# A change to a kernel

A Trainium2 kernel in raw Bass. Each change is traced through the code before it is run; then its result is given, and at the end why.

## The inputs

From the reference program:

~~~python
D_MODEL = 1024
BATCH = 1
SEQ = 512
DEPTH = 2
RMS_EPS = 1e-6
ROPE_THETA = 500000.0
HEAD_DIM = 64
ROPE_DIMS = HEAD_DIM // 4
Q_BLOCK = 128
NEG_INF = -1e30
MLSTM_HEADS = 4
MLSTM_HEAD_DIM = D_MODEL // 2 // MLSTM_HEADS
MLSTM_W = MLSTM_HEADS * MLSTM_HEAD_DIM
MLSTM_CHUNK = 64
CONV_WIDTH = 4
DIFF_HEADS = 4
DIFF_HEAD_DIM = D_MODEL // 2 // DIFF_HEADS // 2
DIFF_W = DIFF_HEADS * 2 * DIFF_HEAD_DIM
NSA_HEADS = D_MODEL // HEAD_DIM
NSA_KV_HEADS = 4
NSA_HEAD_DIM = HEAD_DIM
NSA_Q_W = NSA_HEADS * NSA_HEAD_DIM
NSA_KV_W = NSA_KV_HEADS * NSA_HEAD_DIM
CMP_BLOCK = 32
CMP_STRIDE = 16
CMP_HIDDEN = 256
SEL_BLOCK = 64
N_SEL = 6
N_LOCAL = 2
WINDOW = 256
NSA_Q_BLOCK = 32
FORCE_SCORE = 1e4
FFN_HIDDEN = -(-8 * D_MODEL // (3 * 256)) * 256
EVEN_SPLITS = (2 * MLSTM_W, MLSTM_W, MLSTM_W, MLSTM_HEADS, MLSTM_HEADS, DIFF_W, DIFF_W, DIFF_W)
ODD_SPLITS = (NSA_Q_W,) + (NSA_KV_W,) * 6 + (3 * NSA_HEADS,)
kernel_name = "hybrid_mlstm_diffattn_nsa_swiglu"
~~~

The reference program's inputs, by name, type and shape:

~~~text
x: float32 [1, 512, 1024]
l0_mix_norm: float32 [1024]
l0_w_in: float32 [1024, 3592]
l0_conv_w: float32 [4, 1024]
l0_b_igate: float32 [4]
l0_b_fgate: float32 [4]
l0_mlstm_norm: float32 [4, 128]
l0_lam_q1: float32 [64]
l0_lam_k1: float32 [64]
l0_lam_q2: float32 [64]
l0_lam_k2: float32 [64]
l0_diff_norm: float32 [4, 128]
l0_w_out: float32 [1024, 1024]
l0_ffn_norm: float32 [1024]
l0_w_gate: float32 [1024, 2816]
l0_w_up: float32 [1024, 2816]
l0_w_down: float32 [2816, 1024]
l1_mix_norm: float32 [1024]
l1_w_in: float32 [1024, 2608]
l1_cmp_pos_k: float32 [32, 64]
l1_cmp_w1_k: float32 [2048, 256]
l1_cmp_w2_k: float32 [256, 64]
l1_cmp_pos_v: float32 [32, 64]
l1_cmp_w1_v: float32 [2048, 256]
l1_cmp_w2_v: float32 [256, 64]
l1_b_gate: float32 [16, 3]
l1_w_out: float32 [1024, 1024]
l1_ffn_norm: float32 [1024]
l1_w_gate: float32 [1024, 2816]
l1_w_up: float32 [1024, 2816]
l1_w_down: float32 [2816, 1024]
final_norm: float32 [1024]
~~~

## The kernel

This version passes the check below. Parts that the changes do not touch are left out, as marked.

~~~python
from contextlib import ExitStack
import concourse.bass as bass
from concourse import mybir
ALU = mybir.AluOpType
ACT = mybir.ActivationFunctionType
AX = mybir.AxisListType
F32 = mybir.dt.float32
F32R = mybir.dt.float32r
P = 128
D = 1024
T = 512
KT = D // P
TT = T // P
# ... lines 14 to 17 left out
BIG = 1e30
GROUPS, HEADS, HD = 4, 16, 64
# ... lines 20 to 27 left out
RAW, SPL = 4, 2
ABANKS = 4
C_CONV, C_MLN, C_DFN, C_POSK, C_POSV, PROWS = 40, 72, 76, 80, 96, 112
GAIN = [0, 8, 16, 24, 32]
K_IDENT, K_ONES, K_ROPEC, K_ROPES, K_CAUSAL, K_WIN = 0, 128, 256, 768, 1280, 1792
# ... lines 33 to 47 left out
    col = np.arange(P)
# ... lines 49 to 68 left out
def run(name, count, first=0):
    return [(name, first + j) for j in range(count)]
# ... lines 71 to 79 left out
AT = {unit: u for u, unit in enumerate(UNIT_LIST)}
FIRST = {name: AT[name, 0] for name, _ in UNIT_LIST}
HALVED = [u + 1 for u, (name, _) in enumerate(UNIT_LIST) if name in ("C1K", "C1V") and UNIT_LIST[u + 1][0] != "VSW"]
# ... lines 83 to 89 left out
TILES = ([("X", b) for b in range(8)] + [("PAR", 0)]
         + [("VD", i) for i in range(4)] + [("IF", 0)] + [("VM", i) for i in range(4)]
         + [unit for unit in L0_UNITS if unit[0] in ("QD", "KD", "QK", "O")]
         + [("WO0", m) for m in range(8)] + [("UP0", t) for t in range(2 * HT)] + [("DN0", m) for m in range(8)]
# ... lines 94 to 100 stand in the diff
DECAY_AT = (9, 15, 19, 23)
def block_at(i):
    return i * (i + 1) // 2 * P
def plan_banks():
    bank, used, nxt, turn = {}, [0] * 8, 0, 0
    for kind, k in TILES:
        if kind in ("DN0", "DN1"):
            b, nxt = k % 2, 2
        elif kind in ("UP0", "UP1"):
            b, nxt = k % ABANKS, 0
        elif kind == "IF":
            b = 6
        elif kind == "X":
            b = 6 + k % 2
        elif kind == "PAR":
            b, nxt = 5, nxt + 1
        elif (kind, k) == ("QD", 0):
            b = 7
        elif kind in ("QD", "KD", "QK", "O"):
# ... lines 120 to 127 stand in the diff
            b, nxt = nxt % ABANKS, nxt + 1
        bank[kind, k] = (b, used[b])
# ... lines 130 to 134 left out
NSETS = TT * 2 * HEADS
# ... lines 136 to 142 left out
def set_of(n):
    batch = n // 8
    return *SET_ORDER[batch // 2], 8 * (batch % 2) + n % 8
def set_tiles(i, win):
# ... lines 147 to 176 stand in the diff
def tile_at(m, it=0, step=2):
    return slice(m * T, (m + 1) * T) if isinstance(it, int) else bass.ds(it * (step * T) + m * T, T)
def trunk(nc, A, consts, out):
    with ExitStack() as ctx:
        at = [(nc.sbuf_base + 31) // 32 * 32]
        def place(name, width, dt=F32, offset=None):
            o = at[0] if offset is None else offset
            if offset is None:
                at[0] += (4 * width + 31) // 32 * 32
            return nc.alloc_sbuf_tensor_at(name, [P, width], dt, offset=o)[:, :]
        sems = {}
        def S(name):
            if name not in sems:
                sems[name] = ctx.enter_context(nc.semaphore(name))
            return sems[name]
# ... lines 192 to 194 left out
        y_at = at[0]
# ... lines 196 to 218 left out
        nmx = place("neg_max", 16)
        rsum = place("row_sum", 16)
# ... lines 221 to 226 left out
        def row(name, first, rows, dt=F32):
# ... lines 228 to 255 left out
        qrot = row("q_rot", 8, 8)
# ... lines 257 to 263 left out
        sr = [row(f"score{s}", r, 1) for s, r in enumerate((6, 41, 7, 40, 36, 37, 38, 39))]
        eT = [place(f"probs_T{s}", 8 * T, F32, y_at + 4 * 8 * T * s) for s in range(2)]
        osum = [row(f"branch_sums{s}", 42 + s, 1) for s in range(2)]
# ... lines 267 to 273 left out
        abank = [ctx.enter_context(nc.psum_tensor(f"acc{b}", [P, T], F32)) for b in range(ABANKS)]
        aux = ctx.enter_context(nc.psum_tensor("aux", [P, 4, T], F32))
        ident = kc[:, K_IDENT:K_IDENT + P]
        ones = kc[:, K_ONES:K_ONES + P]
# ... lines 278 to 283 stand in the diff
            return (qk if k < 4 else qd)[:, (k % 4) * T:(k % 4 + 1) * T]
        def step(n):
# ... lines 286 to 302 left out
        def ps(tile):
            b = BANK[tile][0]
            return abank[b] if b < ABANKS else aux[:, b - ABANKS, :]
        def col(m, n=P):
            return slice(m * n, (m + 1) * n)
        def tcol(m):
            return slice(m * T, (m + 1) * T)
        def bank_free(tile):
            return S(f"bank_free{BANK[tile][0]}")
        def wait_bank(eng, tile, it=0, per=0):
            n = BANK[tile][1]
            if n:
                eng.wait_ge(bank_free(tile), n + it * per)
        def wait_taken(eng, tile, it=0, per=0):
            eng.wait_ge(bank_free(tile), BANK[tile][1] + 1 + it * per)
# ... lines 318 to 321 left out
        def load(eng, u, view, src, it=0, per=0):
            if u >= RAW:
                eng.wait_ge(S("split_low"), u - RAW + 1 + it * per)
            eng.dma_start(view, src).then_inc(S(f"raw_in{u % RAW}"), 16)
        def if_columns(w, side):
            return w[:, 0:KT * P].rearrange("p (k s g h) -> p k s g h", s=2, g=2, h=32)[:, :, side, :, 0:4]
        def split_high(act, u, it=0, per=0):
# ... lines 329 to 332 left out
            if u in HALVED:
# ... lines 334 to 337 left out
                act.activation(wh[u % SPL][:, w // 2:w], raw[u % RAW][:, w // 2:w], ACT.Copy)\
# ... lines 339 to 342 left out
            dst, src = wh[u % SPL][:, 0:w], raw[u % RAW][:, 0:w]
            if u == FIRST["IF"]:
                dst, src = if_columns(wh[u % SPL], 0), src.rearrange("p (k g h) -> p k g h", g=2, h=4)
            act.activation(dst, src, ACT.Copy).then_inc(S("split_high"), 1)
        def split_low(dve, u, it=0, per=0):
# ... lines 348 to 359 left out
            dst, src, high = wl[u % SPL][:, 0:w], raw[u % RAW][:, 0:w], wh[u % SPL][:, 0:w]
            if u == FIRST["IF"]:
                dst, high = if_columns(wh[u % SPL], 1), if_columns(wh[u % SPL], 0)
                src = src.rearrange("p (k g h) -> p k g h", g=2, h=4)
# ... lines 364 to 369 stand in the diff
            eng.wait_ge(S("s_turned"), n + count)
            b = n // 8
# ... lines 372 to 378 stand in the diff
                eng.tensor_copy(dst, src).then_inc(S("probs_by_dve"), 1)
        def wait_probs(eng, t):
            eng.wait_ge(S("probs_by_act" if on_act(t) else "probs_by_dve"), taken_before(t))
        block = ctx.enter_context(nc.Block())
        @block.sync
        def _(sp):
# ... lines 385 to 443 left out
        def _(pe):
# ... lines 445 to 835 left out
            def cmp_turn(i):
# ... lines 837 to 841 left out
                for g in range(GROUPS):
                    mm = pe.transpose(aux[:, 2, col(g)], tmp[i % 2][:, col(g)], ident)
                mm.then_inc(S("c_turned"), 1)
            def cmp_sum(i):
                pe.wait_ge(S("c_probsT"), i + 1)
                if i == 0:
                    pe.wait_ge(S("vcb"), 1)
                for g in range(GROUPS):
                    tile = ("OC", 2 * i + g // 2)
                    if g % 2 == 0:
                        wait_bank(pe, tile)
                    mm = pe.matmul(ps(tile)[:, col(g % 2, 256)], cT[i][:, col(g)], vcb[:, col(g, 256)],
                                   start=True, stop=True)
                    if g % 2:
                        mm.then_inc(S("c_sum"), 1)
            def set_scores(n):
                i, win, h = set_of(n)
# ... lines 859 to 865 stand in the diff
                else:
# ... lines 867 to 874 stand in the diff
            for j in range(4):
                token_unit(FIRST["VSW"] + j, [("VSW", i) for i in range(4)], j)
                if j == 0:
                    hidden_turn("C1V")
                    wait_taken(pe, ("GT", 0))
                    for i in range(TT):
                        mm = pe.transpose(aux[:, 2, 48 * i:48 * i + 48], gpre[:, col(i)], ident[0:48, 0:48])
                    mm.then_inc(S("gates_turned"), 1)
                    cmp_scores(2)
                elif j == 1:
                    pe.wait_ge(S("hidden_in"), 3)
                    for g in range(GROUPS):
                        for hc in range(2):
                            mm = pe.matmul(aux[:, 3, col(g, HD)], vhid[hc][:, col(g)], w2v[:, col(hc, HD)],
# ... lines 889 to 892 left out
                if j == 2:
                    pe.wait_ge(S("dup_done"), 4)
# ... lines 895 to 916 stand in the diff
                for g in range(2):
                    v = (keys.start // P + s) * T + 256 * win + (h // 4 + g) * HD
                    mm = pe.matmul(ps(("OB", b))[64 * g:64 * g + 64, :].rearrange("p (h q) -> p h q", q=P),
                                   vsw[:, v:v + HD], probs[:, 4 * g:4 * g + 4, col(s)],
                                   start=(s == 0), stop=(s == tiles - 1))
                if s == tiles - 1:
# ... lines 923 to 931 stand in the diff
                pe.wait_ge(S("o_added"), 8 if i >= 2 else 12 if i == 1 else 15 + half)
                if q < 4:
                    pe.wait_ge(S("s_max"), NSETS)
                else:
                    pe.wait_ge(S("mix_low"), MIXED + q - 3)
                for m in range(4):
# ... lines 938 to 963 stand in the diff
            for first, end in ((P, T), (0, P)):
                pe.wait_ge(S("mix_low"), MIXED + (6 if first else 8))
                for k in range(KT):
# ... lines 967 to 973 stand in the diff
                feature_unit(u + m, ("WO1", m), source=(oh, ol))
            ffn(1)
        @block.scalar
        def _(act):
            def norm_y(n, m, it=0):
                act.activation(yh[:, tile_at(m, it)], hT[:, tile_at(m, it)], ACT.Copy,
                               scale=par[:, gain_at(n, m, it)]).then_inc(S("y_high"), 1)
# ... lines 981 to 984 left out
            def norm_rows(n):
                act.wait_ge(S("norm_rows"), n + 1)
                act.activation(rinv, aux[:, 1, :], ACT.Copy).then_inc(S("rinv"), 1)
            def taken_scaled(dst, tile, i):
                act.activation(dst, ps(tile)[:, :], ACT.Copy, scale=rcol[:, i:i + 1]).then_inc(bank_free(tile), 1)
            for n, name in enumerate(("l0_mix_norm", "l0_ffn_norm", "l1_mix_norm", "l1_ffn_norm", "final_norm")):
# ... lines 991 to 1000 left out
            def rows_taken(i):
                b = 2 * i + 1
                act.wait_ge(S("x_turned"), b + 1)
                act.activation(hT.rearrange("p (m t) -> p m t", t=T)[:, 4:8, col(i)],
                               ps(("X", b))[:, :].rearrange("p (m t) -> p m t", t=P), ACT.Copy)\
                   .then_inc(bank_free(("X", b)), 1)
# ... lines 1007 to 1014 left out
            act.activation(wh[0][:, 0:T], raw[0][:, 0:T], ACT.Copy).then_inc(S("first_high"), 1)
            act.activation(wh[0][:, T:2 * T], raw[0][:, T:2 * T], ACT.Copy).then_inc(S("split_high"), 1)
# ... lines 1017 to 1038 left out
            def post(u):
                name, j = stage_of(u)
                if name in ("VM", "VD") and j == 3:
                    wait_unit(act, u)
                    for i in (0, 2):
                        act.activation(v_dst(name, i), ps((name, i))[:, :].rearrange("p (h n) -> p h n", n=P), ACT.Copy,
                                       scale=rcol[:, i:i + 1]).then_inc(bank_free((name, i)), 1)
                    if name == "VM":
                        act.wait_ge(S("negM_rows"), 4)
                        act.activation(nmb[:, tcol(3)], aux[:, 0, :], ACT.Copy).then_inc(S("negM_taken"), 1)
                elif name == "IF":
# ... lines 1050 to 1052 left out
                    act.activation(grow[0:4, 0:T], grow[0:4, 0:T], ACT.Exp, scale=-1.0).then_inc(S("f_soft"), 1)
                    act.wait_ge(S("f_soft"), 2)
                    act.activation(grow[0:4, 0:T], grow[0:4, 0:T], ACT.Ln, bias=1.0).then_inc(S("f_soft"), 1)
                elif name == "VM" and j == 1:
                    act.wait_ge(S("lam_sums"), 2)
                    act.activation(lame, lams, ACT.Exp).then_inc(S("lam_exps"), 1)
                elif name == "VM" and j == 2:
                    act.wait_ge(S("u_col"), 1)
                    act.activation(em2col, aux[:, 0, 16:32], ACT.Exp, scale=2.0).then_inc(S("exp_negm"), 1)
                    for h in range(3):
                        act.wait_ge(S("negM_rows"), h + 1)
                        act.activation(nmb[:, tcol(h)], aux[:, 1 + h, :], ACT.Copy).then_inc(S("negM_taken"), 1)
# ... lines 1065 to 1073 left out
                elif name in ("Q", "KS", "KW", "VC"):
                    if (name, j) == ("Q", 3):
                        act.wait_ge(S("hidden_turned"), 1)
                        act.activation(hid.rearrange("p (k g n) -> p k g n", k=2, n=CPAD)[:, :, :, 0:NCMP],
                                       aux[:, 3, 0:256].rearrange("p (k m) -> p k m", m=P)[:, :, 0:CCOLS]
                                       .rearrange("p k (g n) -> p k g n", n=NCMP), ACT.Copy).then_inc(S("hidden_in"), 1)
                    if (name, j) == ("Q", 4):
                        act.wait_ge(S("kc_product"), 1)
                        act.activation(kcd, ps(("KCD", 0))[:, 0:P], ACT.Copy).then_inc(bank_free(("KCD", 0)), 1)
# ... lines 1083 to 1126 left out
            def cmp_take(i):
                act.wait_ge(S("c_turned"), i + 1)
                act.activation(cT[i], aux[:, 2, :], ACT.Copy).then_inc(S("c_probsT"), 1)
            def cmp_high(e):
# ... lines 1131 to 1136 left out
                act.activation(kph[:, c * CCOLS:(c + 1) * CCOLS].rearrange("p (g n) -> p g n", n=NCMP),
                               cmp_view(v, c), ACT.Identity,
                               bias=par[:, C_POSK + e:C_POSK + e + 1]).then_inc(S("cmp_high"), 1)
# ... lines 1140 to 1150 left out
            def down_post(layer, m, it=0):
# ... lines 1152 to 1156 left out
                else:
                    act.activation(hg[:, tile_at(m, it)], hT[:, tile_at(m, it)], ACT.Copy,
                                   scale=par[:, gain_at(n, m, it)]).then_inc(S("gained"), 1)
# ... lines 1160 to 1181 left out
            def exponentials(n):
                m, h, i = step(n)
                w = (i + 1) * P
                for j in range(2):
                    s, c = 2 * (n % 4) + j, 2 * (n % 8) + j
                    act.wait_ge(S("d_max"), 2 * n + j + 1)
                    act.activation(sn[s][:, 0:w], sn[s][:, 0:w], ACT.Exp, scale=-1.0, bias=nmx[:, c:c + 1],
                                   accum_out=rsum[:, c:c + 1]).then_inc(S("d_exp"), 1)
            def decay_exp(h):
# ... lines 1191 to 1193 left out
                else:
                    d = decay[2][:, block_at(4):block_at(4) + block_at(3)]
                    act.activation(sn[3], sn[3], ACT.Exp).then_inc(S("m_exp_last"), 1)
                act.activation(d, d, ACT.Exp).then_inc(S("m_exp"), 1)
            def take_probs_T(n):
# ... lines 1199 to 1202 left out
                act.activation(pT[n % 2][:, 0:w], aux[:, 3, 0:w], ACT.Copy).then_inc(S("d_probsT"), 1)
            def head_square(n):
# ... lines 1205 to 1207 left out
                act.activation(osq, OUT[n % 2][:, 0:P], ACT.Square, scale=(P * EPS) ** -0.5,
                               accum_out=hss[:, n:n + 1]).then_inc(S("o_sq"), 1)
# ... lines 1210 to 1234 left out
            for s in range(SLOTS):
# ... lines 1236 to 1240 left out
                if name == "QK":
# ... lines 1242 to 1245 left out
                    act.activation(tmp[2 + q % 2][:, 0:T], tmp[q % 2][:, 3:3 + T], ACT.Copy,
                                   scale=par[:, C_CONV + 24 + j:C_CONV + 25 + j]).then_inc(S("conv_first"), 1)
# ... lines 1248 to 1276 left out
            def rows_high(q):
                i, half = TT - 1 - q // 2, q % 2
                act.wait_ge(S("rows_turned"), q + 1)
# ... lines 1280 to 1306 stand in the diff
            for u in range(FIRST["WO1"], FIRST["UP1"]):
                if u < FIRST["UP1"] - 1:
# ... lines 1309 to 1311 left out
            for h in range(2):
# ... lines 1313 to 1318 left out
                act.activation(hg[:, tokens], hT[:, tokens], ACT.Copy, scale=par[:, gain_at(4, 7)])\
                   .then_inc(S("half_gained"), 1)
                act.wait_ge(S("out_scale"), h + 1)
                for i in (2 * h, 2 * h + 1):
                    act.wait_ge(S("fin_high"), i + 1)
                    act.activation(orow[:, i * D + T:i * D + 2 * T], FIN[i][1][:, :], ACT.Copy,
                                   scale=rcol[:, i:i + 1]).then_inc(S("out_high"), 1)
        @block.vector
        def _(dve):
# ... lines 1328 to 1333 left out
            def mean_square(n):
                if n == 0:
                    dve.wait_ge(S("x_sq"), TT)
                    src = ssx
                else:
                    dve.wait_ge(S("norm_cols"), n)
                    src = aux[:, 0, 0:8].rearrange("p (i w) -> p i w", w=2)[:, :, 0]
                dve.tensor_scalar(msq, src, 1.0 / D, EPS, ALU.mult, ALU.add).then_inc(S("msq"), 1)
# ... lines 1342 to 1348 left out
            def rows_taken(i):
                b = 2 * i
                dve.wait_ge(S("x_turned"), b + 1)
                dve.tensor_copy(hT.rearrange("p (m t) -> p m t", t=T)[:, 0:4, col(i)],
                                ps(("X", b))[:, :].rearrange("p (m t) -> p m t", t=P)).then_inc(bank_free(("X", b)), 1)
# ... lines 1354 to 1388 left out
            dve.tensor_copy(par[:, 8:PROWS], ps(("PAR", 0))[:, 8:PROWS]).then_inc(bank_free(("PAR", 0)), 1)
# ... lines 1390 to 1410 left out
            def rope_swap(r, src):
                dve.stream_shuffle(tmp[2 + r % 2][:, 0:T], src, SWAP).then_inc(S("swapped"), 1)
            def rope_steps(r, src, dst, entries):
# ... lines 1414 to 1419 left out
                dve.tensor_tensor(a, src, ropec, ALU.mult).then_inc(s, 1)
# ... lines 1421 to 1435 left out
            def post(u):
# ... lines 1437 to 1439 left out
                elif name == "IF":
# ... lines 1441 to 1443 left out
                    dve.tensor_tensor(godd, ps(("IF", 0))[64:128, :], rinv[64:128, :], ALU.mult)\
                       .then_inc(bank_free(("IF", 0)), 1)
# ... lines 1446 to 1455 left out
                elif name in ("VM", "VD") and j == 3:
                    wait_unit(dve, u)
                    for i in (1, 3):
                        dve.tensor_scalar(v_dst(name, i), ps((name, i))[:, :].rearrange("p (h n) -> p h n", n=P),
                                          rcol[:, i:i + 1], None, ALU.mult).then_inc(bank_free((name, i)), 1)
# ... lines 1461 to 1536 left out
            def token_take(u, dst):
                name, _ = stage_of(u)
# ... lines 1539 to 1721 left out
            def head_low(k, turn, cols=slice(0, T)):
                h = k % 4
                r = slice(h * T + cols.start, h * T + cols.stop)
                dve.wait_ge(S("mix_high"), turn + 1)
                dve.tensor_tensor(mixl[k // 4][:, r], num(k)[:, cols], mixh[k // 4][:, r].bitcast(F32), ALU.subtract)\
                   .then_inc(S("mix_low"), 1)
            for s in range(SLOTS):
# ... lines 1729 to 1734 left out
                if name in ("QD", "KD"):
                    if s >= 2:
                        dve.wait_ge(S("rope_done"), 3 * (s - 1))
                    take(tmp[s % 2][:, 0:T], (name, j)).then_inc(bank_free((name, j)), 1)
# ... lines 1739 to 1742 left out
                elif name == "QK":
# ... lines 1744 to 1747 left out
                    take(tmp[q % 2][:, 3:3 + T], (name, j)).then_inc(bank_free((name, j)), 1)
                else:
                    take(so[:, tcol(j)], (name, j)).then_inc(bank_free((name, j)), 1)
# ... lines 1751 to 1790 left out
            def select_step(k):
                s = S("topk")
                ph, imp, score, rank, selb = tk[:, 0:128], tk[:, 128:160], tk[:, 160:192], tk[:, 192:224], tk[:, 224:256]
                gt, eq = tk[:, 256:512], tk[:, 512:768]
                j4 = ph.rearrange("p (b r) -> p b r", r=4)
                i8 = imp.rearrange("p (g j) -> p g j", j=8)[:, :, 1:8]
                s3 = score.rearrange("p (g j) -> p g j", j=8)
                other = s3.unsqueeze(2).to_broadcast([P, 4, 8, 8])
                own = s3.unsqueeze(3).to_broadcast([P, 4, 8, 8])
                if k:
                    dve.wait_ge(s, k)
                if k == 0:
                    dve.tensor_reduce(ph.rearrange("p (g n) -> p g n", n=CPAD),
                                      tmp[1][:, 0:T].rearrange("p (g h n) -> p g n h", h=4, n=CPAD), AX.X, ALU.add)\
                       .then_inc(s, 1)
                elif k == 1:
                    dve.tensor_reduce(imp, j4[:, :, 0:3], AX.X, ALU.add).then_inc(s, 1)
                elif k == 2:
                    dve.scalar_tensor_tensor(out=imp, in0=j4[:, :, 3], scalar=0.5, in1=imp, op0=ALU.mult, op1=ALU.add)\
                       .then_inc(s, 1)
                elif k == 3:
                    dve.scalar_tensor_tensor(out=i8, in0=ph.rearrange("p (g j r) -> p g j r", j=8, r=4)[:, :, 0:7, 3],
                                             scalar=0.5, in1=i8, op0=ALU.mult, op1=ALU.add).then_inc(s, 1)
                elif k == 4:
                    dve.tensor_tensor(s3, imp.rearrange("p (g j) -> p g j", j=8),
                                      kc[:, K_SA:K_SA + 8].unsqueeze(1).to_broadcast([P, 4, 8]), ALU.mult)\
                       .then_inc(s, 1)
                elif k == 5:
                    dve.tensor_tensor(s3, s3, kc[:, K_SB:K_SB + 8].unsqueeze(1).to_broadcast([P, 4, 8]), ALU.add)\
                       .then_inc(s, 1)
                elif k == 6:
                    dve.tensor_tensor(gt.rearrange("p (g j k) -> p g j k", j=8, k=8), other, own, ALU.is_gt)\
                       .then_inc(s, 1)
                elif k == 7:
                    dve.tensor_tensor(eq.rearrange("p (g j k) -> p g j k", j=8, k=8), other, own, ALU.is_equal)\
                       .then_inc(s, 1)
                elif k == 8:
                    dve.tensor_tensor(eq.rearrange("p (g m) -> p g m", m=64), eq.rearrange("p (g m) -> p g m", m=64),
                                      kc[:, K_KLT:K_KLT + 64].unsqueeze(1).to_broadcast([P, 4, 64]), ALU.mult)\
                       .then_inc(s, 1)
                elif k == 9:
                    dve.tensor_tensor(gt, gt, eq, ALU.add).then_inc(s, 1)
                elif k == 10:
                    dve.tensor_reduce(rank, gt.rearrange("p (b k) -> p b k", k=8), AX.X, ALU.add).then_inc(s, 1)
                else:
                    dve.tensor_scalar(selb, rank, NSEL - 0.5, -BIG, ALU.is_ge, ALU.mult).then_inc(s, 1)
            def cmp_out(i):
                dve.wait_ge(S("gates"), 1)
                for half in range(2):
                    tile = ("OC", 2 * i + half)
                    dve.wait_ge(S("c_sum"), 2 * i + half + 1)
                    g = gate_of(i, half, 0)
                    dve.tensor_tensor(oacc[:, i * D + half * T:i * D + (half + 1) * T].rearrange("p (h d) -> p h d", d=HD),
                                      ps(tile)[:, :].rearrange("p (h d) -> p h d", d=HD),
                                      g.unsqueeze(2).to_broadcast([P, 8, HD]), ALU.mult).then_inc(bank_free(tile), 1)
            def set_max(n):
# ... lines 1847 to 1854 stand in the diff
                    mask = kc[:, K_CAUSAL + T - w:K_CAUSAL + T]
                else:
# ... lines 1857 to 1886 stand in the diff
                dve.tensor_tensor(ol.rearrange("p (m t) -> p m t", t=T)[:, 4 * half:4 * half + 4, col(i)],
# ... lines 1888 to 1911 stand in the diff
            for u in range(FIRST["WO1"], FIRST["UP1"]):
                if u < FIRST["UP1"] - 1:
# ... lines 1914 to 1916 left out
            for h in range(2):
                tokens = slice(256 * h, 256 * h + 256)
                dve.wait_ge(S("half_done"), h + 1)
                dve.tensor_tensor(hT[:, 7 * T + 256 * h:7 * T + 256 * h + 256], ps(("DN1", 7 - h))[:, tokens],
# ... lines 1921 to 1931 left out
        def _(pool):
# ... lines 1933 to 1951 left out
            def rope(r, src, dst):
# ... lines 1953 to 1955 left out
                pool.tensor_tensor(a, src, ropec, ALU.mult).then_inc(s, 1)
# ... lines 1957 to 2045 left out
                                       selb[:, 8 * g:8 * g + 8].unsqueeze(2).to_broadcast([P, 8, 64]), ALU.add)\
                        .then_inc(S("topk"), 1)
            for b in range(NSETS // 8):
# ... lines 2049 to 2055 stand in the diff
                pool.tensor_tensor(o, o, tmp[b % 2][:, 0:T], ALU.add).then_inc(S("o_added"), 1)
            clear_sum(3)
# ... lines 2058 to 2069 left out
def kernel(**inputs):
# ... lines 2071 to 2076 left out
    for name in _INS:
        a = _np.ascontiguousarray(inputs[name])
        arrays[f"in_{name}_dram"] = a
        aps[name] = nc.dram_tensor(f"in_{name}_dram", a.shape, _mybir.dt.from_np(a.dtype), kind="ExternalInput").ap()
# ... lines 2081 to 2086 left out
~~~

## The check

Each version is built for the chip and then run in the instruction-level simulator with its race detector on. The run must end, and the outputs must be finite and agree with the reference within bounds. A version can fail by a data race, a semaphore race, a deadlock, NaN or inf, wrong values, a read of memory that it has not written, or a refusal by the build. The simulator fills memory that was never written with NaN and refuses most reads of bytes that still belong to an earlier tile.

## Change 1, to the kernel above

~~~diff
--- before.py
+++ after.py
@@ -94,7 +94,7 @@
          + [("KC", 0), ("KC", 1), ("VC", 0), ("VC", 1), ("KS", 0), ("KS", 1), ("KW", 0), ("KW", 1)]
          + [("Q", m) for m in range(5)] + [("KCD", 0), ("Q", 5), ("Q", 6), ("Q", 7), ("GT", 0)]
          + [("VSW", i) for i in range(4)]
-         + [("OC", k) for k in range(8)] + [(kind, k) for k in range(16) for kind in ("OB", "OT")]
+         + [("OC", k) for k in range(8)] + [("OB", k) for k in range(16)]
          + [("WO1", m) for m in range(8)] + [("UP1", t) for t in range(2 * HT)] + [("DN1", m) for m in range(8)])
 SLOTS = 20
 SLOT0 = AT["QD", 0]
@@ -120,8 +120,8 @@
             b, turn = turn, 1 - turn
         elif kind == "OC":
             b = k % 2
-        elif kind in ("OB", "OT"):
-            b = int(kind == "OT")
+        elif kind == "OB":
+            b = 0
         elif kind == "WO0":
             b = (1, 0, 2, 3)[k % 4]
         else:
@@ -147,30 +147,64 @@
     return min(i + 1, 3) if win else i + 1
 def set_keys(i, win):
     return slice((i + 1 - set_tiles(i, win)) * P, (i + 1) * P)
-def values_at(b):
-    return 8 * b + 12
-def sums_turned_at(b):
-    i, win, _ = set_of(8 * b)
-    return values_at(b) + 2 * set_tiles(i, win)
-ROWS_AT = (128, 128, 130, 130, 132, 132)
-def rows_at(n):
-    return [q for q, at in enumerate(ROWS_AT) if at == n]
-def batches_at(at, n):
-    return [b for b in range(NSETS // 8) if at(b) == n]
+BATCHES = NSETS // 8
+def batch_tiles(b):
+    return set_tiles(*set_of(8 * b)[0:2])
+ROUNDS = []
+for _b in range(BATCHES):
+    _step = 4 if batch_tiles(_b) >= 3 else 8
+    ROUNDS += [range(_n, _n + _step) for _n in range(8 * _b, 8 * _b + 8, _step)]
+LAST_ROUND = [max(k for k, sets in enumerate(ROUNDS) if sets[0] // 8 == b) for b in range(BATCHES)]
+def round_of(n):
+    return next(k for k, sets in enumerate(ROUNDS) if n in sets)
+def sets_in(k):
+    return ROUNDS[k] if 0 <= k < len(ROUNDS) else range(0)
+def score_bank(n):
+    sets = ROUNDS[round_of(n)]
+    r = n - sets[0]
+    return r if len(sets) == 4 else r // 4 * 2 + r % 2
+def score_column(n):
+    sets = ROUNDS[round_of(n)]
+    return 256 * ((n - sets[0]) // 2 % 2) if len(sets) == 8 else 0
+def scores_seen(n):
+    sets = ROUNDS[round_of(n)]
+    return n + 1 if len(sets) == 4 else n // 4 * 4 + 4
+def maxima_before(n):
+    k = round_of(n)
+    before = ROUNDS[k - 1]
+    return before[0] + len(before) // 2 * (1 + score_bank(n) // 2)
+def probs_column(n):
+    return 256 * (n // 8 % 2) if batch_tiles(n // 8) <= 2 else 0
+VALUE_STEPS = []
+for _b in range(BATCHES):
+    _w = batch_tiles(_b)
+    _first = 2 if _w >= 3 and _b < 7 else _w
+    VALUE_STEPS += [(LAST_ROUND[_b] + 2 + (s >= _first), _b, s) for s in range(_w)]
+def values_in(k):
+    return [(b, s) for at, b, s in VALUE_STEPS if at == k]
+def values_end(b):
+    return max(at for at, c, _ in VALUE_STEPS if c == b)
+def ended_in(k):
+    return [b for b in range(BATCHES) if values_end(b) == k]
+END_ROUND = values_end(BATCHES - 1) + 1
 TAKES = []
-for _n in range(0, NSETS, 2):
-    TAKES += [(_n, 2)] if set_tiles(*set_of(_n)[0:2]) <= 2 else [(_n, 1), (_n + 1, 1)]
+for _b in range(BATCHES):
+    _count = {1: 4, 2: 2}.get(batch_tiles(_b), 1)
+    TAKES += [(_n, _count) for _n in range(8 * _b, 8 * _b + 8, _count)]
 TAKE_OF = {first + k: t for t, (first, count) in enumerate(TAKES) for k in range(count)}
+def takes_in(k):
+    return [t for t, (first, _) in enumerate(TAKES) if first in sets_in(k)]
 def on_act(t):
-    return t % 3 == 0
+    return batch_tiles(TAKES[t][0] // 8) >= 2 and t % 2 == 0
 def taken_before(t):
     return sum(on_act(k) == on_act(t) for k in range(t + 1))
-def turn_bank(n):
-    return 2 + (n // 2 if TAKES[TAKE_OF[n]][1] == 2 else n) % 2
+TURNS = []
+for _k in range(END_ROUND + 1):
+    TURNS += [("probs", t) for t in takes_in(_k - 1)] + [("sums", b) for b in ended_in(_k - 1)]
+TURN_AT = {turn: p for p, turn in enumerate(TURNS)}
 def turn_column(n):
-    return n % 2 * set_tiles(*set_of(n)[0:2]) * P if TAKES[TAKE_OF[n]][1] == 2 else 0
-def taken_first(n):
-    return [max(TAKE_OF[m] for m in range(n) if turn_bank(m) == turn_bank(n) and TAKE_OF[m] < TAKE_OF[n])] if n >= 2 else []
+    first, _ = TAKES[TAKE_OF[n]]
+    return (n - first) * batch_tiles(n // 8) * P
 def gain_at(n, m, it=0):
     c = GAIN[n] + m
     return slice(c, c + 1) if isinstance(it, int) else bass.ds(it * 2 + c, 1)
@@ -278,6 +312,7 @@
         ropec, ropes = kc[:, K_ROPEC:K_ROPEC + T], kc[:, K_ROPES:K_ROPES + T]
         FIN = [[abank[2], abank[3]], [aux[:, 2, :], aux[:, 3, :]], [abank[1], aux[:, 1, :]], [abank[2], abank[3]]]
         SCORE = [aux[:, 0, :], aux[:, 1, :], abank[2][:, :], abank[3][:, :]]
+        TURN = [aux[:, 2, :], aux[:, 3, :], abank[1][:, :]]
         TR = abank[2][:, 0:P]
         OUT = [abank[3][:, :], aux[:, 2, :]]
         def num(k):
@@ -364,6 +399,14 @@
             dve.tensor_tensor(dst, src, high.bitcast(F32), ALU.subtract).then_inc(S("split_low"), 1)
         def cmp_view(v, c):
             return kvd[v].rearrange("p (g t) -> p g t", t=T)[:, :, 2 * c:2 * c + 16 * (NCMP - 1) + 1:16]
+        def turn_bank(turn):
+            return TURN[TURN_AT[turn] % 3]
+        def scores_at(n):
+            c, w = score_column(n), batch_tiles(n // 8) * P
+            return SCORE[score_bank(n)][:, c:c + w]
+        def probs_at(n):
+            c, w = probs_column(n), batch_tiles(n // 8) * P
+            return sr[n % 8][:, c:c + w]
         def take_probs(eng, t):
             n, count = TAKES[t]
             w = set_tiles(*set_of(n)[0:2]) * P
@@ -372,7 +415,7 @@
             if b >= 2:
                 eng.wait_ge(S("s_sum"), b - 1)
             dst = eT[b % 2].rearrange("p (h t) -> p h t", t=T)[:, n % 8:n % 8 + count, 0:w]
-            src = aux[:, turn_bank(n), 0:count * w].rearrange("p (h t) -> p h t", h=count)
+            src = turn_bank(("probs", t))[:, 0:count * w].rearrange("p (h t) -> p h t", h=count)
             if on_act(t):
                 eng.activation(dst, src, ACT.Copy).then_inc(S("probs_by_act"), 1)
             else:
@@ -859,7 +902,7 @@
                 keys = set_keys(i, win)
                 a = slice(64 * (h % 2), 64 * (h % 2) + 64)
                 if n >= 4:
-                    pe.wait_ge(S("s_max"), n // 2 * 2 - 2)
+                    pe.wait_ge(S("s_max"), maxima_before(n))
                 elif n >= 2:
                     for k in range(4):
                         wait_taken(pe, ("VSW", k))
@@ -867,8 +910,7 @@
                     pe.wait_ge(S("c_masked"), TT)
                 k = (kwd if win else ksd)[a, (h // 4) * T + keys.start:(h // 4) * T + keys.stop]
                 q = slice((h // 2) * T + i * P, (h // 2) * T + (i + 1) * P)
-                pe.matmul(SCORE[n % 4][:, 0:keys.stop - keys.start], qrot[a, q], k,
-                          start=True, stop=True).then_inc(S("s_scores"), 1)
+                pe.matmul(scores_at(n), qrot[a, q], k, start=True, stop=True).then_inc(S("s_scores"), 1)
             cmp_scores(0)
             hidden_unit("C1V", 3)
             cmp_scores(1)
@@ -895,22 +937,32 @@
                     pe.wait_ge(S("rope_done"), 60)
                     set_scores(0)
                     set_scores(1)
-            def set_turn(n):
-                i, win, h = set_of(n)
-                pe.wait_ge(S("s_exp"), n + 1)
-                if n == 0:
+            def wait_turn_bank(turn):
+                p = TURN_AT[turn]
+                if p < 2:
                     pe.wait_ge(S("c_probsT"), TT)
-                for t in taken_first(n):
-                    wait_probs(pe, t)
-                c = turn_column(n)
-                for s in range(set_tiles(i, win)):
-                    mm = pe.transpose(aux[:, turn_bank(n), c + s * P:c + (s + 1) * P], sr[n % 8][:, col(s)], ident)
-                mm.then_inc(S("s_turned"), 1)
+                elif p == 2:
+                    wait_taken(pe, ("OC", 7))
+                else:
+                    kind, k = TURNS[p - 3]
+                    if kind == "probs":
+                        wait_probs(pe, k)
+                    else:
+                        pe.wait_ge(S("sums_taken"), k + 1)
+            def take_turn(t):
+                first, count = TAKES[t]
+                wait_turn_bank(("probs", t))
+                for n in range(first, first + count):
+                    pe.wait_ge(S("s_exp"), n + 1)
+                    c, probs = turn_column(n), probs_at(n)
+                    for s in range(batch_tiles(n // 8)):
+                        mm = pe.transpose(turn_bank(("probs", t))[:, c + s * P:c + (s + 1) * P], probs[:, col(s)], ident)
+                    mm.then_inc(S("s_turned"), 1)
             def set_values(b, s):
                 i, win, h = set_of(8 * b)
                 keys, tiles = set_keys(i, win), set_tiles(i, win)
                 if s == 0:
-                    for t in range(TAKE_OF[8 * b + 7] - 2, TAKE_OF[8 * b + 7] + 1):
+                    for t in range(TAKE_OF[8 * b + 7] - 1, TAKE_OF[8 * b + 7] + 1):
                         wait_probs(pe, t)
                     wait_bank(pe, ("OB", b))
                 probs = eT[b % 2].rearrange("p (h t) -> p h t", t=T)
@@ -923,9 +975,9 @@
                     mm.then_inc(S("s_sum"), 1)
             def sums_turn(b):
                 wait_taken(pe, ("OB", b))
-                wait_bank(pe, ("OT", b))
+                wait_turn_bank(("sums", b))
                 for a in range(4):
-                    mm = pe.transpose(ps(("OT", b))[:, col(a)], osum[b % 2][:, col(a)], ident)
+                    mm = pe.transpose(turn_bank(("sums", b))[:, col(a)], osum[b % 2][:, col(a)], ident)
                 mm.then_inc(S("sums_turned"), 1)
             def rows_turn(q):
                 i, half = TT - 1 - q // 2, q % 2
@@ -938,26 +990,27 @@
                     f = i * D + (4 * half + m) * P
                     mm = pe.transpose(SCORE[q % 4][:, col(m)], oacc[:, f:f + P], ident)
                 mm.then_inc(S("rows_turned"), 1)
-            for n in range(0, sums_turned_at(NSETS // 8 - 1) + 2, 2):
-                if n == 6:
-                    cmp_sum(3)
-                if 2 <= n < NSETS:
+            cmp_sum(0)
+            set_scores(2)
+            set_scores(3)
+            cmp_sum(1)
+            cmp_sum(2)
+            cmp_sum(3)
+            for k in range(1, END_ROUND):
+                for n in sets_in(k):
                     set_scores(n)
-                    set_scores(n + 1)
-                if n < 6:
-                    cmp_sum(n // 2)
-                for m in (n - 4, n - 3):
-                    if 0 <= m < NSETS:
-                        set_turn(m)
-                for b in batches_at(sums_turned_at, n):
+                for t in takes_in(k - 1):
+                    take_turn(t)
+                for b in ended_in(k - 1):
                     sums_turn(b)
-                for b in range(NSETS // 8):
-                    s = (n - values_at(b)) // 2
-                    if 0 <= s < set_tiles(*set_of(8 * b)[0:2]):
-                        set_values(b, s)
-                for q in rows_at(n):
-                    rows_turn(q)
-            rows_turn(6)
+                if k == len(ROUNDS):
+                    for q in range(4):
+                        rows_turn(q)
+                if k == END_ROUND - 1:
+                    for q in range(4, 6):
+                        rows_turn(q)
+                for b, s in values_in(k):
+                    set_values(b, s)
             u = FIRST["WO1"]
             unit_split(u)
             wait_bank(pe, ("WO1", 0))
@@ -967,7 +1020,11 @@
                     f = slice(k * T + first, k * T + end)
                     mm = mm3(ps(("WO1", 0))[:, first:end], wh[u % SPL][:, col(k)], wl[u % SPL][:, col(k)],
                              oh[:, f], ol[:, f], k == 0, k == KT - 1)
-                    if first and k == 3:
+                    if first and k == 1:
+                        sums_turn(BATCHES - 1)
+                    if first and k == 2:
+                        rows_turn(6)
+                    if first and k == 6:
                         rows_turn(7)
             mm.then_inc(S("unit_done"), 1)
             for m in range(1, 8):
@@ -1280,27 +1337,32 @@
                 act.activation(oh.rearrange("p (m t) -> p m t", t=T)[:, 4 * half:4 * half + 4, col(i)],
                                SCORE[q % 4].rearrange("p (m t) -> p m t", t=P), ACT.Copy)\
                    .then_inc(S("mix_high"), 1)
-            for n in range(0, sums_turned_at(NSETS // 8 - 1) + 2, 2):
-                if n == 68:
+            def take_sums(b):
+                if b >= 2:
+                    act.wait_ge(S("sums_turned"), b - 1)
+                act.wait_ge(S("s_sum"), b + 1)
+                act.activation(osum[b % 2], ps(("OB", b))[:, :], ACT.Copy).then_inc(bank_free(("OB", b)), 1)
+            def set_exp(n):
+                b = n // 8
+                act.wait_ge(S("s_max"), n + 1)
+                if b >= 2 and n % 8 == 0:
+                    act.wait_ge(S("s_coef"), b - 1)
+                act.activation(probs_at(n), probs_at(n), ACT.Exp, scale=-1.0, bias=nmx[:, n % 16:n % 16 + 1],
+                               accum_out=rsum[:, n % 16:n % 16 + 1]).then_inc(S("s_exp"), 1)
+            for k in range(END_ROUND + 1):
+                if k == 17:
                     split_high(act, FIRST["WO1"] + 1)
-                for b in batches_at(sums_turned_at, n):
-                    if b >= 2:
-                        act.wait_ge(S("sums_turned"), b - 1)
-                    act.wait_ge(S("s_sum"), b + 1)
-                    act.activation(osum[b % 2], ps(("OB", b))[:, :], ACT.Copy).then_inc(bank_free(("OB", b)), 1)
-                for m in range(n, min(n + 2, NSETS)):
-                    i, win, h = set_of(m)
-                    w = set_tiles(i, win) * P
-                    act.wait_ge(S("s_max"), m + 1)
-                    if m >= 16 and m % 8 == 0:
-                        act.wait_ge(S("s_coef"), m // 8 - 1)
-                    act.activation(sr[m % 8][:, 0:w], sr[m % 8][:, 0:w], ACT.Exp, scale=-1.0,
-                                   bias=nmx[:, m % 16:m % 16 + 1], accum_out=rsum[:, m % 16:m % 16 + 1])\
-                       .then_inc(S("s_exp"), 1)
-                for t, (first, _count) in enumerate(TAKES):
-                    if first in (n - 4, n - 3) and on_act(t):
-                        take_probs(act, t)
-                for q in rows_at(n):
+                for b in ended_in(k - 1):
+                    take_sums(b)
+                sets, taken = sets_in(k), [t for t in takes_in(k - 1) if on_act(t)]
+                behind = (0, 1) if len(sets) == 4 else (1, 3)
+                for r, n in enumerate(sets):
+                    set_exp(n)
+                    if r in behind and taken:
+                        take_probs(act, taken.pop(0))
+                for t in taken:
+                    take_probs(act, t)
+                for q in range(4) if k == len(ROUNDS) else range(4, 6) if k == END_ROUND - 1 else ():
                     rows_high(q)
             for q in range(6, 8):
                 rows_high(q)
@@ -1847,8 +1909,8 @@
                 i, win, h = set_of(n)
                 w = set_tiles(i, win) * P
                 if n >= 8:
-                    dve.wait_ge(S("s_turned"), n - 7)
-                dve.wait_ge(S("s_scores"), n + 1)
+                    dve.wait_ge(S("s_turned"), n - 7 if probs_column(n) == 0 and n < 80 else n - 15)
+                dve.wait_ge(S("s_scores"), scores_seen(n))
                 if win:
                     mask = kc[:, K_WIN + 3 * P - w:K_WIN + 3 * P]
                 elif i < TT - 1:
@@ -1857,30 +1919,29 @@
                     mask = selm[:, tcol(h // 4)]
                     if h % 4 == 0:
                         dve.wait_ge(S("topk"), 16)
-                dve.tensor_tensor_reduce(sr[n % 8][:, 0:w], SCORE[n % 4][:, 0:w], mask, -(HD ** -0.5), BIG,
+                dve.tensor_tensor_reduce(probs_at(n), scores_at(n), mask, -(HD ** -0.5), BIG,
                                          ALU.add, ALU.min, nmx[:, n % 16:n % 16 + 1]).then_inc(S("s_max"), 1)
             def batch_coef(b):
                 i, win, h = set_of(8 * b)
                 c = 8 * (b % 2)
                 dve.wait_ge(S("s_exp"), 8 * b + 8)
                 if b >= 2:
-                    wait_taken(dve, ("OT", b - 2))
+                    dve.wait_ge(S("sums_taken"), b - 1)
                 dve.reciprocal(coef[:, c:c + 8], rsum[:, c:c + 8]).then_inc(S("s_recip"), 1)
                 dve.wait_ge(S("s_recip"), b + 1)
                 dve.tensor_tensor(coef[:, c:c + 8], coef[:, c:c + 8], gate_of(i, h // 8, 1 + win), ALU.mult)\
                    .then_inc(S("s_coef"), 1)
             def batch_out(b):
                 c = 8 * (b % 2)
-                tile = ("OT", b)
                 dve.wait_ge(S("sums_turned"), b + 1)
                 dve.wait_ge(S("s_coef"), b + 1)
                 if b >= 2:
                     dve.wait_ge(S("o_added"), b - 1)
                 dve.tensor_tensor(tmp[b % 2][:, 0:T].rearrange("p (g a d) -> p a g d", g=2, d=HD),
-                                  ps(tile)[:, :].rearrange("p (a g d) -> p a g d", g=2, d=HD),
+                                  turn_bank(("sums", b)).rearrange("p (a g d) -> p a g d", g=2, d=HD),
                                   coef[:, c:c + 8].rearrange("p (g a) -> p a g", a=4).unsqueeze(3)
                                   .to_broadcast([P, 4, 2, HD]), ALU.mult)\
-                   .then_inc(bank_free(tile), 1)
+                   .then_inc(S("sums_taken"), 1)
             def rows_low(q):
                 i, half = TT - 1 - q // 2, q % 2
                 dve.wait_ge(S("mix_high"), MIXED + q + 1)
@@ -1888,24 +1949,28 @@
                                   SCORE[q % 4].rearrange("p (m t) -> p m t", t=P),
                                   oh.bitcast(F32).rearrange("p (m t) -> p m t", t=T)[:, 4 * half:4 * half + 4, col(i)],
                                   ALU.subtract).then_inc(S("mix_low"), 1)
-            for n in range(0, sums_turned_at(NSETS // 8 - 1) + 4, 2):
-                if n == 68:
+            for k in range(END_ROUND + 1):
+                if k == 17:
                     split_low(dve, FIRST["WO1"] + 1)
-                if n < NSETS:
+                for b in range(BATCHES):
+                    if LAST_ROUND[b] + 2 == k:
+                        batch_coef(b)
+                sets, taken = sets_in(k), [t for t in takes_in(k - 1) if not on_act(t)]
+                behind = (2, 3) if len(sets) == 4 else (4, 7)
+                for r, n in enumerate(sets):
                     set_max(n)
-                    set_max(n + 1)
-                if n < 8:
-                    cmp_out(n // 2)
-                if 12 <= n < 36:
-                    select_step(n // 2 - 6)
-                for t, (first, _count) in enumerate(TAKES):
-                    if first in (n - 4, n - 3) and not on_act(t):
-                        take_probs(dve, t)
-                if n >= 10 and n % 8 == 2 and n < NSETS + 10:
-                    batch_coef(n // 8 - 1)
-                for b in batches_at(sums_turned_at, n - 2):
+                    if k < 2 and r % 2:
+                        cmp_out(2 * k + r // 2)
+                    if r in behind and taken:
+                        take_probs(dve, taken.pop(0))
+                for t in taken:
+                    take_probs(dve, t)
+                if 3 <= k < 9:
+                    select_step(2 * k - 6)
+                    select_step(2 * k - 5)
+                for b in ended_in(k - 1):
                     batch_out(b)
-                for q in rows_at(n):
+                for q in range(4) if k == len(ROUNDS) else range(4, 6) if k == END_ROUND - 1 else ():
                     rows_low(q)
             for q in range(6, 8):
                 rows_low(q)
@@ -2049,7 +2114,7 @@
                 if b == 2:
                     select_masks()
                 i, win, h = set_of(8 * b)
-                wait_taken(pool, ("OT", b))
+                pool.wait_ge(S("sums_taken"), b + 1)
                 o = oacc[:, i * D + (h // 8) * T:i * D + (h // 8 + 1) * T]
                 if b:
                     pool.wait_ge(S("o_added"), b)
~~~

### Trace

Step 1. The hunks, in order.
- TILES: the OT tiles go. OB 0 to 15 stay.
- `plan_banks`: OB is always bank 0.
- Schedule helpers: ROUNDS, score banks and columns, `maxima_before`, `scores_seen`, `probs_column`, VALUE_STEPS, TAKES, `on_act` and TURNS replace the `n`-stepped schedule.
- `TURN` is three banks: aux 2, aux 3, abank 1. New views `scores_at`, `probs_at`, `turn_bank`.
- `take_probs` reads `turn_bank`.
- `set_scores`: new `s_max` threshold and new target.
- PE: `wait_turn_bank`, `take_turn` and `sums_turn` on semaphore `sums_taken`. The main loop now runs by rounds, with `cmp_sum(0..3)` all in front of it.
- PE, WO1 0: `sums_turn(15)`, `rows_turn(6)` and `rows_turn(7)` sit inside its first pass.
- ACT: `take_sums`, `set_exp`, round loop.
- DVE: `set_max` waits and views, `batch_coef` and `batch_out` on `sums_taken`, round loop with `cmp_out(2 * k + r // 2)`.
- Pool waits on `sums_taken`.

Step 2. The schedule numbers. SET_ORDER is left out. `rows_turn` waits for `o_added` 8 when i >= 2, 12 when i is 1 and 15 or 16 when i is 0. So batches 0-7 have i of 2 or 3 (3 or 4 tiles), 8-11 have 2 tiles and 12-15 have 1. ROUNDS then has 16 rounds of 4 sets and 8 rounds of 8, so 24. LAST_ROUND is 2b+1 for b < 8, then b+8. Values end in round 2b+4 for b < 7, in 17 for b = 7 and in b+10 after that. END_ROUND is 26. One batch ends per round at most.

Step 3. Are the score banks protected on reuse? n=4: `maxima_before` = 0 + 2*(1+0) = 2, so sets 0 and 1 have been read from aux 0 and 1. n=6 waits for 4. n=64 is in bank 0 and waits 60+2 = 62; its r=4 waits 64. n=72, after an 8-set round, waits 64+4 = 68, and r=4 waits 72. In 8-set rounds r=0 and r=2 share bank 0 at columns 0 and 256, 256 columns each at most. The DVE waits `n // 4 * 4 + 4`, so both halves are written before either is read. The row tile is `64 * (h % 2)`: r=0 and r=2 are both even, so one bank gets a single row tile, which avoids the row-tile collision that the Trainium skill's "PSUM — Partial Sum Buffer" describes. This holds.

Step 4. Is `sr[n % 8]` overwritten while live? n < 72 waits `s_turned >= n-7`, the set 8 back. Batch 9 writes columns 256:512 and waits n-15, which covers batch 7. Batch 8's columns 0:256 stay untouched. Batch 10 (n >= 80) writes column 0 and waits for batch 8. Column n % 16 of `nmx` is also safe, since set n-16 was transposed and therefore exponentiated. No overlap remains.

Step 5. Turn banks. There are 64+16+8 = 88 takes and 16 sums, so 104 turns. PE follows the TURNS order, and turn p waits for the taking of turn p-3. p=2 waits for OC 7 taken, the last older user of abank 1. `s_turned` rises once per set, and a take waits n+count. The last turns are 99 and 100 (probs 86, 87), then sums 13, 14 and 15. Sums 13 lies in abank 1, which no `bank_free` count records. From `nxt` = 2 after DN0, 22 tiles lead to WO1 0 in bank 0 and WO1 1 in bank 1. Before WO1 1, `rows_turn(6)` waits `o_added >= 15`, and Pool reaches that only after `sums_taken >= 15`, so bank 1 has been read.

Step 6. The start of the loop. PE now issues, after `set_scores(0)` and `set_scores(1)`:
`cmp_sum(0)`, `set_scores(2)`, `set_scores(3)`, `cmp_sum(1)`, `cmp_sum(2)`, `cmp_sum(3)`, and only then round 1 with `set_scores(4)`.
Tiles of `cmp_sum(i)` are OC 2i and 2i+1, in banks 0 and 1 by `b = k % 2`. Each does `wait_bank(pe, tile)` on even g, which waits for the previous tile of that bank to be taken:
- `cmp_sum(1)`: OC 2 needs OC 0 taken, by `cmp_out(0)`.
- `cmp_sum(2)`: OC 4 needs OC 2 taken, by `cmp_out(1)`.
- `cmp_sum(3)`: OC 6 needs OC 4 taken, by `cmp_out(2)`.

Step 7. When does the DVE reach those? In its loop `set_max(n)` comes first, then `if k < 2 and r % 2: cmp_out(2 * k + r // 2)`.
- k=0: max 0, max 1, `cmp_out(0)`, max 2, max 3, `cmp_out(1)`.
- k=1: max 4, max 5, `cmp_out(2)`, max 6, max 7, `cmp_out(3)`.
Of the score sets, `cmp_out(0)` needs only sets 0 and 1, and `cmp_out(1)` needs sets 2 and 3, all issued by PE before the matching `cmp_sum`. So `cmp_sum(1)` and `cmp_sum(2)` proceed. `cmp_out(2)` stands behind `set_max(4)`, which waits `s_scores >= scores_seen(4)` = 5. PE has issued four score matmuls, so `s_scores` is 4.

Step 8. Can the cycle be broken elsewhere? PE stands at `cmp_sum(3)`, g=0, on `bank_free0`, which lacks the one increment for OC 4. `wait_taken` uses the index plus one, and each tile of bank 0 contributes exactly one increment. The only increment for OC tiles is in `cmp_out`, on the DVE. Other bank 0 increments would come from OB 0, later on PE's queue. The DVE stands at `set_max(4)`, and its increment would come from `set_scores(4)`, behind `cmp_sum(3)` on the same PE queue. The Trainium skill's "PSUM — Partial Sum Buffer" calls the VectorE queue strict FIFO and says that matmuls start in program order, so neither passes its wait. The hidden SET_ORDER does not matter here: were batch 0 narrow, round 0 would hold 8 sets and `set_max(4)` would wait for 8, with still only 4 issued.

Step 9. Was the old order free of this? Old PE: scores 4 and 5 came at n=4 before `cmp_sum(2)`, and `cmp_sum(3)` followed at n=6. Old DVE: max 4, max 5, `cmp_out(2)` at n=4. So `cmp_out(2)` could run before `cmp_sum(3)` was needed. The change pulls `cmp_sum(3)` in front of scores 4 and 5, and that creates the cycle.

Step 10. The tail, briefly. `take_sums(15)` runs at k=26 on ACT, with `s_sum` 16 coming from PE at k=25. `wait_bank` of WO1 0 sees all OBs taken. `batch_out(15)` waits for `sums_turned` 16, which PE issues in the first pass at k == 1. `rows_turn(7)` at k == 6 waits `o_added >= 16`, fed by that. No second cycle shows there.

Step 11. Weighing. The score, probability and turn-bank accounting holds. The one fault is certain on every schedule and early: PE in `cmp_sum(3)` waits for `cmp_out(2)`, the DVE waits in `set_max(4)` for `set_scores(4)`, and that sits behind `cmp_sum(3)`. No output has been written by then, and no race precedes it in the lines read. The forecast is a deadlock.

Verdict before the run: it deadlocks (chance of passing: 3 in 100).

### Result

The version deadlocked.

~~~text
DeadlockException: Deadlock detected!
simulate(): machine quiescent with 54 timeline(s) still parked — deadlock:
  core 0 I-3229: parked on SemWait { wait: SyncWait { sync_type: semaphore, id: 131, ant_name: Some("bank_free0"), wait_mode: sem_ge_imm, wait_value: Some(37), wait_reg: None }, receive_overhead_ns: 29 }
  core 0 I-394: parked on SemWait { wait: SyncWait { sync_type: semaphore, id: 110, ant_name: Some("split_low"), wait_mode: sem_ge_imm, wait_value: Some(128), wait_reg: None }, receive_overhead_ns: 0 }
  core 0 I-6171: parked on SemWait { wait: SyncWait { sync_type: semaphore, id: 177, ant_name: Some("s_max"), wait_mode: sem_ge_imm, wait_value: Some(5), wait_reg: None }, receive_overhead_ns: 8 }
[cut]
~~~

## Trying a fix

Steps 6 to 8 found this: I-3229, at `bank_free0` 37, is likely the PE in `cmp_sum(3)`; I-6171, at `s_max` 5, is the ACT's `set_exp(4)`. A repair must issue sets 4 and 5 before `cmp_sum(3)`, yet keep it before `take_turn(2)`, which waits for OC 7.

~~~diff
--- before.py
+++ after.py
@@ -996,8 +996,9 @@
             cmp_sum(1)
             cmp_sum(2)
-            cmp_sum(3)
             for k in range(1, END_ROUND):
                 for n in sets_in(k):
                     set_scores(n)
+                if k == 1:
+                    cmp_sum(3)
                 for t in takes_in(k - 1):
                     take_turn(t)
~~~

Scores 4 to 7 wait only for maxima 2 and 4, so `set_max(4)`, `set_max(5)` and `cmp_out(2)` run and free bank 0 for OC 6. `cmp_out(3)` then frees bank 1 before `take_turn(2)`, and precedes the DVE's take 3. Semaphore totals stay the same. The later rounds and the tail show no second cycle when recounted, but the deadlock hid them, and SET_ORDER is not printed. A pass is likely. Chance of passing: 88 in 100.

The patched version passed the check.

The run confirms that the cycle is gone and that no later round or the tail deadlocks or races in the simulator; the patched version was not run on a chip. The patch cures the fault and gives up only the hoist of `cmp_sum(3)` in front of round 1's scores. Its place behind sets 6 and 7 adds no wait that blocks: those need at most maxima 4, which `cmp_sum(2)` already implies through `cmp_out(1)`. The sentence that a repair must issue sets 4 and 5 before `cmp_sum(3)` was too strict: by the printed code, moving `cmp_out(2)` ahead of `set_max(4)` on the DVE would break the cycle as well (not run).

## Why change 1 failed

The deciding rule, from the code and the page "PSUM — Partial Sum Buffer" of the Trainium skill, is that a wait must not depend on work queued behind it: VectorE is strict FIFO and matmuls start in program order. Before the change, scores 4 and 5 were issued ahead of `cmp_sum(3)`, which stood under `if n == 6:`. A chip would hang too (not run).

The trace in hindsight. Steps 6 to 8 decided it, and they hold. The pass after moving only this call supports step 10's view that no second cycle blocks the tail, and it showed no race in the banks of steps 3 to 5; for a chip that rests on the code alone. Step 2 inferred the tile widths from the `o_added` thresholds because SET_ORDER is left out; step 8 rightly showed that the fault does not depend on it.

To carry over. When a change hoists a PSUM producer on PE ahead of a loop, find the consumer that frees its bank and check that neither it nor anything ahead of it on its own queue waits, directly or through another engine, for work that PE issues behind the hoisted wait.
